# A change to a kernel

A Trainium2 kernel in raw Bass. Each change is traced through the code before it is run; then its result is given, and at the end why.

## The inputs

From the reference program:

~~~python
D_MODEL = 1024
BATCH = 1
SEQ = 512
DEPTH = 2
MIX_WIDTH = D_MODEL
POOL_WIDTH = MIX_WIDTH // 4
POOL_WINDOWS = (2, 4, 8, 16)
POOL_GROUPS = len(POOL_WINDOWS)
POOL_GROUP_DIM = POOL_WIDTH // POOL_GROUPS
HEAD_DIM = 64
ATTN_WIDTH = MIX_WIDTH - POOL_WIDTH
N_HEADS = ATTN_WIDTH // HEAD_DIM
DILATED_PATTERNS = ((128, 1), (512, 4), (2048, 16))
ROPE_THETA = 500000.0
ROPE_DIM = HEAD_DIM // 4
D_FF = 2816
IN_PROJ_WIDTH = POOL_WIDTH + 3 * ATTN_WIDTH
NORM_EPS = 1e-6
MASK_VALUE = -1e30
DEPTH_2 = 1
D_MIX = D_MODEL
D_A = D_MIX // 2
D_B = D_MIX - D_A
H_A = D_A // HEAD_DIM
H_B = D_B // HEAD_DIM
N_KV = 2
GQA = H_B // N_KV
D_KV = N_KV * HEAD_DIM
CHUNK = 128
CMP_BLOCK = 32
CMP_STRIDE = 16
CMP_HIDDEN = 256
SEL_BLOCK = 64
N_SELECT = 16
WINDOW = 512
Q_BLOCK = 128
N_GATES = 3
D_IN = 2 * D_A + D_B + 6 * D_KV + N_GATES * H_B
D_FF_2 = int(math.ceil(8 * D_MODEL / 3 / 256)) * 256
EPS = 1e-6
NEG = -1e30
FORCE = 1e4
_first_inputs = second_inputs
def setup_inputs(seed=0):
    out = dict(first_inputs(seed))
    for name, value in second_inputs(seed + 1).items():
        if name != "x":
            out[name + "_2"] = value
    return out
def setup_inputs(seed=0):
    import zlib
    import numpy as np
    out = dict(_drawn_inputs(seed))
    spreads = {}
    factors = {}
    for name, (base, spread) in spreads.items():
        noise = np.random.default_rng([zlib.crc32(name.encode()), seed]).standard_normal(out[name].shape)
        drawn = base * np.exp(spread * noise) if base else spread * noise
        out[name] = __import__('jax').numpy.asarray(drawn.astype(out[name].dtype))
    for name, factor in factors.items():
        out[name] = (out[name] * factor).astype(out[name].dtype)
    return out
~~~

## The kernel

This version passes the check below. Parts that the changes do not touch are left out, as marked.

~~~python
from contextlib import ExitStack
import numpy as np
import concourse.bass as bass
from concourse import mybir
F32 = mybir.dt.float32
F32R = mybir.dt.float32r
I32 = mybir.dt.int32
ALU = mybir.AluOpType
ACT = mybir.ActivationFunctionType
P = 128
T = 512
D = 1024
KT = D // P
DEPTH = 2
DFF = 2816
FT = DFF // P
NQ = T // P
HD = 64
EPS = 1e-6
SCALE = HD ** -0.5
NEG = -1e30
# ... lines 22 to 26 left out
NKV = 2
NCMP = (T - 32) // 16 + 1
CH = 256
NGATE = 24
SLABS = 16
U_FFN = 3 * FT
U_PROJ = 2 + 3 * PAIRS
U_OUT = KT
U_LAYER = 2 * U_FFN + U_PROJ + U_OUT
U_PROJ2 = 18
# ... lines 37 to 43 left out
def shape_constants():
# ... lines 45 to 48 left out
    band = np.where(count > 0, np.log(np.maximum(count, 1)) / SCALE, NEG)
# ... lines 50 to 67 left out
def build(nc, d):
    ctx = ExitStack()
    with ctx:
        def sem(name):
            return ctx.enter_context(nc.semaphore(name))
        def sb(name, shape, dt=F32, at=ctx):
            return at.enter_context(nc.sbuf_tensor(name, shape, dt))
        parts = ExitStack()
        xh = sb("xh", [P, KT, T], F32R, at=parts)
        xl = sb("xl", [P, KT, T], F32R, at=parts)
# ... lines 78 to 86 stand in the diff
        wl = sb("wl", [P, 2, 8, P], F32R)
        sq = sb("sq", [P, 4, T])
        rstd = sb("rstd", [P, T])
        ident = sb("ident", [P, P])
        ones = sb("ones", [P, P])
        gains = sb("gains", [P, DEPTH, 3, KT])
        gains2 = sb("gains2", [P, 4, KT])
# ... lines 94 to 97 left out
        band = sb("band", [P, T + 384], at=block1)
        invcount = sb("invcount", [P, 2, T], at=block1)
        ropecol = sb("ropecol", [P, 4], at=block1)
        poolw = sb("poolw", [P, DEPTH, 2, HD], at=block1)
        poolscale = sb("poolscale", [P, DEPTH, 2], at=block1)
# ... lines 103 to 135 left out
        mix2 = ExitStack()
        gu = sb("gu", [P, 4, T], at=mix2)
# ... lines 138 to 146 left out
        gates = sb("gates", [P, NQ, NGATE], at=mix2)
        vec2 = sb("vec2", [P, 3, 4], at=mix2)
        poscol = sb("poscol", [P, 2, SLABS], at=mix2)
        w2k = sb("w2k", [P, 2, P], at=mix2)
        w2v = sb("w2v", [P, 2, HD], at=mix2)
        kdup = sb("kdup", [P, 2, NKV, T], at=mix2)
# ... lines 153 to 159 stand in the diff
        gv = sb("gv", [P, 4, T], at=comp)
        gvtok = sb("gvtok", [P, 4, NQ, P], at=comp)
        wst = sb("wst", [P, 8, P], at=comp)
        vs2 = sb("vs2", [P, 2, T], at=comp)
        def svt(t):
            return shifted[:, t % 2, :].rearrange("p (c n) -> p c n", c=NQ)
# ... lines 166 to 169 left out
        hid = sb("hid", [P, 2, 2, NKV * NCMP], at=comp)
        comp.close()
        attn2 = ExitStack()
        mh2 = sb("mh2", [P, KT, T], F32R, at=attn2)
        ml2 = sb("ml2", [P, KT, T], F32R, at=attn2)
# ... lines 175 to 182 stand in the diff
        ptc = sb("ptc", [P, 2, T], at=attn2)
        smax2 = sb("smax2", [P, 2, 2], at=attn2)
        sneg2 = sb("sneg2", [P, 2, 2], at=attn2)
        sden2 = sb("sden2", [P, 2, 2], at=attn2)
        srec2 = sb("srec2", [P, 2, 2], at=attn2)
        coef2 = sb("coef2", [P, 2, 2], at=attn2)
# ... lines 189 to 192 left out
        B = [ctx.enter_context(nc.psum_tensor(f"bank{i}", [P, T], F32)) for i in range(8)]
        raw_in = [sem("raw_in0"), sem("raw_in1")]
        x_in = [sem("x_in0"), sem("x_in1")]
        gains_in = sem("gains_in")
        const_in = sem("const_in")
# ... lines 198 to 205 left out
        unit_used = sem("unit_used")
        x_done = sem("x_done")
# ... lines 208 to 211 left out
        xl_done = sem("xl_done")
# ... lines 213 to 250 left out
        evac2 = sem("evac2")
# ... lines 252 to 256 left out
        mean2 = sem("mean2")
# ... lines 258 to 273 left out
        cmp_done = sem("cmp_done")
        v2_mm = sem("v2_mm")
        v2_done = sem("v2_done")
# ... lines 277 to 281 left out
        sv_add = sem("sv_add")
        a_done = sem("a_done")
        norm_mul = sem("norm_mul")
        mh2_done = sem("mh2_done")
        ml2_done = sem("ml2_done")
        stage_open = sem("stage_open")
        staged = sem("staged")
        s2_done = sem("s2_done")
        turn2 = sem("turn2")
        t2_done = sem("t2_done")
# ... lines 292 to 306 left out
        pv2_done = sem("pv2_done")
        hi2_done = sem("hi2_done")
# ... lines 309 to 317 stand in the diff
        def _(sp):
            sp.dma_start(posi[:, :], d["positions"].to_broadcast([P, T])).then_inc(pos_in, 16)
            sp.dma_start(ropecol[:, :], d["c_rope"]).then_inc(pos_in, 16)
            sp.dma_start(x[:, 0:4, :], d["x"][:, 0:4, :]).then_inc(x_in[0], 16)
            def load_pair(pair, e, first):
                if not first:
# ... lines 324 to 332 left out
            for dst, name in ((wst, "ws_2"), (causal, "c_causal"), (tri, "c_tri"), (cmpbias, "c_cmpbias"),
                              (cmpseen, "c_cmpseen"), (wg, "wg_2"), (gateb, "gate_b_2"), (vec2, "vec_2"),
                              (poscol, "pos_2"), (w2v, "w2v_2")):
                sp.dma_start(dst[tuple([slice(None)] * len(dst.shape))], d[name]).then_inc(const2_in, 16)
# ... lines 337 to 352 left out
        def _(pool):
            with pool.Fori(0, U_ALL // 4) as i:
                for e in range(2):
                    for h in range(2):
# ... lines 357 to 361 left out
                        src = raw[:, e, h, :].rearrange("p (k n) -> p k n", k=8)
# ... lines 363 to 368 left out
        def _(pe):
# ... lines 370 to 375 left out
            def split_product(bank, slot, k, rh, rl, start, stop):
                mm = nc.tensor.matmul(bank, wh[:, slot, k, :], rh, start=start, stop=False)
                mm = nc.tensor.matmul(bank, wh[:, slot, k, :], rl, start=False, stop=False)
# ... lines 379 to 387 left out
            def first_unit(ready, u, bank):
                pe.wait_ge(split_done, u + 1)
                for k in range(KT):
                    pe.wait_ge(xl_done, ready * 8 + (k + 1))
                    mm = split_product(bank[:, :], 0, k, xh[:, k, :], xl[:, k, :], k == 0, k == KT - 1)
                mm.then_inc(unit_used, 1)
            def unit_blocks(u, slot, bank, ks, hi=xh, lo=xl):
                for k in ks:
                    if k == 0:
                        pe.wait_ge(split_done, u + 1)
                    mm = split_product(bank[:, :], slot, k, hi[:, k, :], lo[:, k, :], k == 0, k == KT - 1)
                if ks[-1] == KT - 1:
                    mm.then_inc(unit_used, 1)
# ... lines 401 to 430 left out
            def mixer1(l):
# ... lines 432 to 443 left out
                def pair_steps(j, e, more):
# ... lines 445 to 471 left out
                    def values(s):
# ... lines 473 to 478 left out
                        for kt in range(NQ):
                            mm = nc.tensor.matmul(B[7][:, c:c + HD], pt[:, s % 2, kt * P:(kt + 1) * P],
# ... lines 481 to 483 left out
                    for s in range(8):
# ... lines 485 to 493 left out
                        if s in (2, 4) and not more:
# ... lines 495 to 498 left out
                            for h in (0, HD):
                                mm = nc.tensor.matmul(B[t][h:h + HD, :], poolw_now[h:h + HD, t, :],
# ... lines 501 to 539 left out
            u0 = U_BLOCK2
# ... lines 541 to 543 left out
            def gate_products():
                pe.wait_ge(wg_done, 1)
                for k in range(KT):
                    o = B[0][0:NGATE, :]
                    nc.tensor.matmul(o, wgh[:, k, :], xh[:, k, :], start=(k == 0), stop=False)
                    nc.tensor.matmul(o, wgh[:, k, :], xl[:, k, :], start=False, stop=False)
                    mm = nc.tensor.matmul(o, wgl[:, k, :], xh[:, k, :], start=False, stop=(k == KT - 1))
# ... lines 551 to 557 stand in the diff
                tr.then_inc(gate_tr, 1)
            def sum_squares2(n, src, bank):
                for t in range(4):
                    pe.wait_ge(sq2_done, 4 * n + t + 1)
                    mm = nc.tensor.matmul(bank[:, :], ones[:, :], src[:, t, :], start=(t == 0), stop=(t == 3))
                mm.then_inc(ss2_done, 1)
            def hidden(which, bank):
                pe.wait_ge(blk_done, 4 * which + 4)
                pe.wait_ge((w1k_in, w1v_in)[which], 16)
                for s in range(SLABS):
                    mm = nc.tensor.matmul(bank[0:NKV * NCMP, 0:CH], blk[:, which, s, :], w1[:, s, :],
                                          start=(s == 0), stop=(s == SLABS - 1))
                mm.then_inc(hid_mm, 1)
# ... lines 571 to 577 left out
            def compressed_keys():
                pe.wait_ge(hid_done, 1)
                for m in range(2):
                    mm = nc.tensor.matmul(B[2][:, 0:NKV * NCMP], w2k[:, m, :], hid[:, 0, m, :],
                                          start=(m == 0), stop=(m == 1))
                mm.then_inc(cmp_mm, 1)
            def compressed_values():
                pe.wait_ge(hid_done, 2)
                pe.wait_ge(gate_a, 1)
                for kv in range(NKV):
                    for m in range(2):
                        mm = nc.tensor.matmul(B[0][0:NCMP, HD * kv:HD * (kv + 1)],
# ... lines 590 to 592 left out
            def gated_turn(t):
                pe.wait_ge(vn_done, t + 1)
                pe.wait_ge(hid_done, 2)
                if t >= 2:
                    pe.wait_ge(gt_done, t - 1)
                for c in range(NQ):
                    tr = nc.tensor.transpose(B[1 + 2 * (t % 2)][:, c * P:(c + 1) * P], gv[:, t, c * P:(c + 1) * P],
                                             ident[:, :])
                tr.then_inc(gt_mm, 1)
            def spatial(t):
                pe.wait_ge(gt_done, t + 1)
                pe.wait_ge(ws_done, 1)
                pe.wait_ge(gates_done, 1)
                if t >= 2:
                    pe.wait_ge(sv_add, t - 1)
                for h in range(2):
                    for c in range(NQ):
                        mm = nc.tensor.matmul(B[2 * (t % 2)][HD * h:HD * (h + 1), c * P:(c + 1) * P],
                                              gvtok[:, t, c, HD * h:HD * (h + 1)], wst[:, 2 * t + h, :],
                                              start=True, stop=True)
                mm.then_inc(sv_mm, 1)
            def token_values(n):
                pe.wait_ge(evac2, 13 + n)
                pe.wait_ge(gt_done, 3 + n)
                for kt in range(NQ):
                    tr = nc.tensor.transpose(B[1 + 2 * n][:, kt * P:(kt + 1) * P], vs2[:, n, kt * P:(kt + 1) * P],
                                             ident[:, :])
                tr.then_inc(v2_mm, 1)
            between = {
                3: [lambda: hidden(0, B[3])],
# ... lines 623 to 635 stand in the diff
                    pe.wait_ge(evac2, n - 3)
                unit_blocks(u0 + n, n % 2, B[4 + n % 4], range(KT))
                for product in between.get(n, ()):
                    product()
            def turn2_(g, s):
# ... lines 641 to 644 left out
                for c, bank in ((0, B[6]), (1, B[0])):
                    for kt in range(i + 1):
                        tr = nc.tensor.transpose(bank[:, kt * P:(kt + 1) * P], sc2[:, s % 4, c, kt * P:(kt + 1) * P],
                                                 ident[:, :])
                tr.then_inc(tr2_done, 1)
            def compressed_scores(g, hh):
# ... lines 651 to 658 stand in the diff
                for i in range(NQ):
                    tr = nc.tensor.transpose(B[5][0:NCMP, i * P:(i + 1) * P], scc[:, i, :], ident[:, :])
                tr.then_inc(ctr_done, 1)
            def values2(g, s):
                hh, i = s // 4, TILES2[s % 4]
                h = HD * (hh % 2)
# ... lines 665 to 670 stand in the diff
                o = B[7][h:h + HD, i * P:(i + 1) * P]
                for c in range(2):
                    for kt in range(i + 1):
                        nc.tensor.matmul(o, vst[:, c, kt, :], pt2[:, s % 2, c, kt * P:(kt + 1) * P],
                                         start=(c == 0 and kt == 0), stop=False)
# ... lines 676 to 688 stand in the diff
                        nc.tensor.matmul(o, qs2[:, hh, i * P:(i + 1) * P], kh2[:, c, 0:n], start=True, stop=False)
                        mm = nc.tensor.matmul(o, qs2[h:h + HD, hh, i * P:(i + 1) * P], kl2[h:h + HD, c, 0:n],
                                              start=False, stop=True)
                    mm.then_inc(s2_done, 1)
# ... lines 693 to 701 left out
                        compressed_turn(g, s // 4)
                for s in range(16, 17 + LAG2):
                    if s - LAG2 < 16:
# ... lines 705 to 721 stand in the diff
            act.nop().then_inc(cpt_done, 1)
            def squares(prep, m):
# ... lines 724 to 744 left out
            def high_q(pair, e):
                act.wait_ge(rope_done, pair * 2 + 1)
                for a in range(2):
                    r = slice(HD * a, HD * (a + 1))
                    nc.scalar.activation(qs[r, e, a, :], qk[r, 0, :], ACT.Copy).then_inc(qk_hi, 1)
# ... lines 750 to 816 left out
            def root_of(n):
                act.wait_ge(mean2, n + 1)
                nc.scalar.activation(rstd2[:, :], rstd2[:, :], ACT.Sqrt).then_inc(root2, 1)
# ... lines 820 to 823 left out
            def hidden_copy(which, bank):
                act.wait_ge(hid_tr, which + 1)
                nc.scalar.activation(hid[:, which, :, :],
                                     bank[:, CH:CH + 2 * HD].rearrange("p (m n) -> p m n", m=2)[:, :, 0:NKV * NCMP],
                                     ACT.Copy).then_inc(hid_done, 1)
# ... lines 829 to 832 left out
            for t in range(4):
                act.wait_ge(gelu_done, t + 1)
                nc.scalar.activation(oall[:, t, :], gv[:, t, :], ACT.Square).then_inc(sq2_done, 1)
# ... lines 836 to 842 left out
            gelu(7, gu[:, 3, :])
            act.wait_ge(gate_a, 1)
            nc.scalar.activation(qall[0:NGATE, 0, :], qall[0:NGATE, 0, :], ACT.Sigmoid, bias=gateb[:, 0:1])\
                .then_inc(gate_b, 1)
            for t in range(4):
# ... lines 848 to 862 stand in the diff
                    nc.scalar.activation(mh2[:, base + t, :], src[:, t, :], ACT.Copy).then_inc(mh2_done, 1)
            normed(1, gu, oall, 0)
            def copy_turn2(g, s):
# ... lines 866 to 869 left out
                for c, bank in ((0, B[6]), (1, B[0])):
                    nc.scalar.activation(pt2[:, s % 2, c, 0:n], bank[:, 0:n], ACT.Copy).then_inc(pte2_done, 1)
            def compressed_exp(g, hh):
                act.wait_ge(ct_done, g * 4 + (hh + 1))
                nc.scalar.activation(scc[:, :, :], scc[:, :, :], ACT.Exp, scale=SCALE).then_inc(ce_done, 1)
            def compressed_copy(g, hh):
                act.wait_ge(ctr_done, g * 4 + (hh + 2))
                if hh >= 2:
# ... lines 878 to 889 stand in the diff
                    if s >= LAG2:
                        copy_turn2(g, s - LAG2)
                    act.wait_ge(neg2_done, g * 16 + (s + 1))
                    for c in range(2):
                        src = sc2[:, s % 4, c, 0:n]
                        nc.scalar.activation(src, src, ACT.Exp, bias=sneg2[:, s % 2, c:c + 1], scale=SCALE,
# ... lines 896 to 912 left out
        def _(dve):
            V = nc.vector
            dve.nop().then_inc(t_done, 2)
            dve.nop().then_inc(ml_done, 1)
            dve.nop().then_inc(otok_done, 1)
            dve.nop().then_inc(sq_used, 4)
            dve.nop().then_inc(t2_done, 4)
            dve.nop().then_inc(o2_done, 1)
# ... lines 921 to 932 left out
            V.tensor_scalar(k[:, :], a[:, :], 1.0 / TURN, MAGIC, ALU.mult, ALU.add).then_inc(tables_done, 1)
            dve.wait_ge(tables_done, 1)
            V.tensor_scalar(k[:, :], k[:, :], -MAGIC, None, ALU.add).then_inc(tables_done, 1)
            for n, c in enumerate((C1, C2, C3)):
                dve.wait_ge(tables_done, 2 + n)
                V.scalar_tensor_tensor(a[:, :], k[:, :], -c, a[:, :], ALU.mult, ALU.add).then_inc(tables_done, 1)
# ... lines 939 to 941 left out
            V.tensor_scalar(k[:, :], a[:, :], TURN / 4, None, ALU.add).then_inc(trig, 1)
# ... lines 943 to 945 left out
            V.tensor_tensor(k[:, :], k[:, :], cosr[:, :], ALU.add).then_inc(trig, 1)
            dve.wait_ge(trig, 6)
            V.tensor_scalar(k[:, :], k[:, :], PI, -PI, ALU.min, ALU.max).then_inc(trig, 1)
# ... lines 949 to 956 stand in the diff
            V.tensor_scalar(sin[:, :], sin[:, :], ropecol[:, 3:4], None, ALU.mult).then_inc(tables_done, 1)
            dve.wait_ge(tables_done, 7)
            def inverse_rms(prep, bank):
                V.tensor_scalar(rstd[:, :], bank[:, :], 1.0 / D, EPS, ALU.mult, ALU.add).then_inc(mean_done, 1)
# ... lines 961 to 963 left out
            def norm(prep, number, bank):
                dve.wait_ge(sq_done, prep * 8 + 2)
                V.tensor_tensor(rstd[:, :], sq[:, 0, :], sq[:, 1, :], ALU.add).then_inc(sq_used, 2)
                for m in range(2, KT):
                    dve.wait_ge(sq_done, prep * 8 + (m + 1))
                    dve.wait_ge(sq_used, prep * 8 + (m + 4))
                    V.tensor_tensor(rstd[:, :], rstd[:, :], sq[:, m % 4, :], ALU.add).then_inc(sq_used, 1)
                dve.wait_ge(ss_done, number + 1)
                inverse_rms(prep, bank)
            def low_part(ready, m, g):
# ... lines 974 to 986 stand in the diff
                    low_part(ready, KT - 1, g(KT - 1))
            def feed_forward(n):
                def evacuate(f, e):
                    if not isinstance(f, int):
                        dve.wait_ge(act_done, f + (n * FT - 1))
                    for j, dst in ((0, gn), (1, un)):
                        dve.wait_ge(unit_used, f * 2 + (ffn_unit[0] + (j + 3)))
                        V.tensor_tensor(dst[:, e, :], B[2 * e + j][:, :], rstd[:, :], ALU.mult)\
                            .then_inc(gu_evac, 1)
                def finish(f, e, at):
# ... lines 997 to 1004 left out
                    V.tensor_tensor(lo, un[:, e, :], h.bitcast(F32), ALU.subtract).then_inc(act_done, 1)
# ... lines 1006 to 1008 left out
                with dve.Fori(1, FT // 2) as i:
                    evacuate(i * 2, 0)
                    finish(i * 2 - 1, 1, bass.ds(i * 2 - 1, 1))
                    evacuate(i * 2 + 1, 1)
                    finish(i * 2, 0, bass.ds(i * 2, 1))
                finish(FT - 1, 1, FT - 1)
            ffn_unit = [0]
            def down_done(n, u0):
# ... lines 1017 to 1022 stand in the diff
                dve.wait_ge(pool_step, ps + 2)
                def rope(pair, which, u, bank, part=None):
                    n = pair * 2 + which
                    if part != 1:
                        dve.wait_ge(unit_used, u + 3)
# ... lines 1028 to 1032 left out
                    if part != 0:
                        dve.wait_ge(rope_a, n * ROPE_READS + ROPE_READS)
                        dve.nop().then_inc(proj_read, 1)
# ... lines 1036 to 1074 left out
                add, mul, sub = ALU.add, ALU.mult, ALU.subtract
# ... lines 1076 to 1147 left out
            with dve.Fori(0, DEPTH) as l:
# ... lines 1149 to 1163 left out
                uo = l * U_LAYER + (U_FFN + U_PROJ)
# ... lines 1165 to 1178 left out
            u0 = U_BLOCK2
# ... lines 1180 to 1182 left out
            V.tensor_tensor(wgl[:, :, :], wg[:, :, :], wgh[:, :, :].bitcast(F32), ALU.subtract).then_inc(wg_done, 1)
# ... lines 1184 to 1186 left out
            def bank(n):
                dve.wait_ge(unit_used, u0 + n + 3)
                return B[4 + n % 4]
            def scaled(n, dst, last):
                V.tensor_tensor(dst, bank(n)[:, :], rstd[:, :], ALU.mult).then_inc(last, 1)
            def inverse_rms2(n, b, width):
                dve.wait_ge(ss2_done, n + 1)
                V.tensor_scalar(rstd2[:, :], b[:, :], 1.0 / width, EPS, ALU.mult, ALU.add).then_inc(mean2, 1)
                dve.wait_ge(root2, n + 1)
                V.reciprocal(rstd2[:, :], rstd2[:, :]).then_inc(rstd2_done, 1)
                dve.wait_ge(rstd2_done, n + 1)
            def normalised_v():
# ... lines 1199 to 1203 left out
            def gate_sums():
                dve.wait_ge(gate_mm, 1)
                V.tensor_tensor(qall[0:NGATE, 0, :], B[0][0:NGATE, :], rstd[0:NGATE, :], ALU.mult).then_inc(gate_a, 1)
            def gate_columns():
                dve.wait_ge(gate_tr, 1)
                V.tensor_copy(gates[:, :, :], B[0][:, 0:NQ * NGATE].rearrange("p (i n) -> p i n", i=NQ))\
# ... lines 1210 to 1216 stand in the diff
                V.tensor_copy(vcall[0:NCMP, :, :], B[0][0:NCMP, 0:NKV * HD].rearrange("p (a n) -> p a n", a=NKV))\
                    .then_inc(cmp_done, 1)
            def gated(t):
                dve.wait_ge(gelu_done, 8)
                dve.wait_ge(sv_mm, t + 1)
                if t >= 2:
                    dve.wait_ge(a_done, t - 1)
                V.tensor_tensor(svt(t), B[2 * (t % 2)][:, :].rearrange("p (c n) -> p c n", c=NQ),
# ... lines 1225 to 1233 stand in the diff
                if 2 <= n < 6:
                    scaled(n, gv[:, n - 2, :], gelu_in)
# ... lines 1236 to 1268 left out
                elif n >= 14:
                    scaled(n, qall[:, n - 14, :], half2)
                    halves[0] += 1
                    dve.wait_ge(half2, halves[0])
                else:
                    scaled(n, gu[:, n - 6, :], gelu_in)
                    dve.wait_ge(gelu_in, n - 1)
# ... lines 1276 to 1294 stand in the diff
            def compressed_max(g, hh):
# ... lines 1296 to 1302 stand in the diff
                dve.wait_ge(ct_step, H * 2 + 2)
                V.tensor_tensor(scc[:, :, :], scc[:, :, :], wide(cmax[:, :]), ALU.subtract).then_inc(ct_done, 1)
            def compressed_normalise(g, hh):
                H = g * 4 + hh
                dve.wait_ge(ce_done, H + 1)
                V.reduce_sum(cden[:, :], scc[:, :, :], mybir.AxisListType.X).then_inc(cn_step, 1)
# ... lines 1309 to 1311 left out
                V.tensor_tensor(cden[:, :], cden[:, :], gst[:, :, 0, hh], ALU.mult).then_inc(cn_step, 1)
                dve.wait_ge(cn_step, H * 4 + 3)
                V.tensor_tensor(scc[:, :, :], scc[:, :, :], wide(cden[:, :]), ALU.mult).then_inc(cn_step, 1)
# ... lines 1315 to 1345 stand in the diff
                    G = g * 16 + s
                    dve.wait_ge(exp2_done, G * 2 + 2)
                    V.reciprocal(srec2[:, par, :], sden2[:, par, :]).then_inc(rec2_done, 1)
                    dve.wait_ge(rec2_done, G + 1)
                    V.tensor_tensor(coef2[:, par, :], srec2[:, par, :], gst[:, i, 1:3, hh], ALU.mult)\
# ... lines 1351 to 1355 left out
                def output2(t2, done):
                    dve.wait_ge(pv2_done, done)
                    V.tensor_scalar(oall[:, bass.ds(g * 2 + t2, 1), :].rearrange("p a t -> p (a t)"), B[7][:, :],
                                    1.0, None, ALU.mult).then_inc(o2_done, 1)
                for s in range(16):
# ... lines 1361 to 1366 left out
                    dve.nop().then_inc(turn2, 1)
                    for c in range(2):
                        V.tensor_tensor_reduce(sc2[:, s % 4, c, 0:n], B[1 + 2 * c + par][:, 0:n], tri[:, off:off + n],
                                               1.0, -3.0e38, ALU.add, ALU.max, smax2[:, par, c:c + 1])\
                            .then_inc(t2_done, 1)
                    dve.wait_ge(t2_done, G * 2 + 6)
# ... lines 1373 to 1378 stand in the diff
                        compressed_max(g, s // 4)
                    if s % 4 == 1 and s > 4:
                        compressed_normalise(g, s // 4)
                    if s == 8 + LAG2:
                        output2(0, g * 16 + 10)
                normalise2(15)
                output2(1, g * 16 + 18)
# ... lines 1386 to 1392 stand in the diff
            updates(1.0, down_done(4, uo + U_OUT))
            dve.wait_ge(sq_used, 10 * 8 + 4)
            inverse_rms(9, B[0])
            for m in range(KT):
                V.scalar_tensor_tensor(x[:, m, :], x[:, m, :], gains2[:, 3, m:m + 1], rstd[:, :], ALU.mult, ALU.mult)\
# ... lines 1398 to 1434 left out
        "gains": tiles(np.stack([a["ffn1_norm"], a["mix_norm"], a["ffn2_norm"]], 1)),
        "gains2": tiles(np.stack([a["final_norm"], a["norm_mix_w_2"][0], a["norm_ffn_w_2"][0], a["final_norm_w_2"]])),
        "poolw": a["pool_w"].reshape(DEPTH, 2, P, HD).transpose(2, 0, 1, 3),
        "poolscale": tiles(a["pool_scale"]),
# ... lines 1439 to 1463 left out
~~~

## The check

Each version is built for the chip and then run in the instruction-level simulator with its race detector on. The run must end, and the outputs must be finite and agree with the reference within bounds. A version can fail by a data race, a semaphore race, a deadlock, NaN or inf, wrong values, a read of memory that it has not written, or a refusal by the build. The simulator fills memory that was never written with NaN and refuses most reads of bytes that still belong to an earlier tile. The race detector takes semaphore waits and drains, with what follows from them, as order. Queue order serves between TensorE's matmuls and transposes, except in the row-tile case below; on another engine it does not order a compute instruction's write after an earlier compute instruction's read, whatever the distance. It also counts as data races, when nothing orders them, two engines on one PSUM bank and 32-partition quadrant, reads included; two matmuls from different row tiles of one tiling mode into one bank and quadrant; and two Pool instructions in which different Q7 cores both read or both write the same 16 partitions, the cores being counted from each operand's start partition. A wait on an engine's compute instruction covers its earlier compute instructions. Most reads of SBUF or PSUM bytes last written under another tensor's name are refused, padding included.

## Change 1, to the kernel above

~~~diff
--- before.py
+++ after.py
@@ -78,9 +78,8 @@
         parts.close()
         sc2 = sb("sc2", [P, 4, 2, T])
         pt2 = sb("pt2", [P, 2, 2, T])
-        kst = sb("kst", [P, 2, T])
         vst = sb("vst", [P, 2, NQ, HD])
-        parts_rest = sb("parts_rest", [P, T])
+        parts_rest = sb("parts_rest", [P, 3, T])
         x = sb("x", [P, KT, T])
         raw = sb("raw", [P, 2, 2, 8 * P])
         wh = sb("wh", [P, 2, 8, P], F32R)
@@ -153,7 +152,7 @@
         vall = sb("vall", [P, 2, NQ, P], at=mix2)
         qall = sb("qall", [P, 4, T], at=mix2)
         oall = sb("oall", [P, 4, T], at=mix2)
-        kcall = sb("kcall", [P, NKV, NCMP], at=mix2)
+        kcall = sb("kcall", [P, NKV, NCMP + 1], at=mix2)
         vcall = sb("vcall", [P, NKV, HD], at=mix2)
         rstd2 = sb("rstd2", [P, T], at=mix2)
         comp = ExitStack()
@@ -175,8 +174,8 @@
         qs2 = sb("qs2", [P, 4, T], F32R, at=attn2)
         kh2 = sb("kh2", [P, 2, T], F32R, at=attn2)
         kl2 = sb("kl2", [P, 2, T], F32R, at=attn2)
-        qst = sb("qst", [P, 2, T], at=attn2)
-        kcst = sb("kcst", [P, NCMP], at=attn2)
+        kch = sb("kch", [P, NCMP + 1], F32R, at=attn2)
+        kcl = sb("kcl", [P, NCMP + 1], F32R, at=attn2)
         vcst = sb("vcst", [P, HD], at=attn2)
         gst = sb("gst", [P, NQ, 3, 4], at=attn2)
         scc = sb("scc", [P, NQ, NCMP], at=attn2)
@@ -309,9 +308,10 @@
         lo2_done = sem("lo2_done")
         o2_done = sem("o2_done")
         fin_done = sem("fin_done")
-        N_CONST = 7
+        N_CONST = 5
         N_CONST2 = 14
-        STAGED = 9
+        STAGED = 4
+        LOW_PARTS = 7
         LAYER_COPIES = 3
         block = ctx.enter_context(nc.Block())
         @block.sync
@@ -551,7 +551,7 @@
                 mm.then_inc(gate_mm, 1)
             def gate_turn():
                 pe.wait_ge(gate_b, 1)
-                pe.wait_ge(cmp_done, 2)
+                pe.wait_ge(cmp_done, 3)
                 for i in range(NQ):
                     tr = nc.tensor.transpose(B[0][:, NGATE * i:NGATE * (i + 1)], qall[0:NGATE, 0, i * P:(i + 1) * P],
                                              ident[0:NGATE, 0:NGATE])
@@ -623,13 +623,12 @@
                 5: [gate_products, lambda: hidden_turn(0, B[3])],
                 7: [lambda: hidden(1, B[1]), lambda: pe.wait_ge(hid_done, 1), lambda: sum_squares2(0, oall, B[3])],
                 8: [compressed_keys, lambda: hidden_turn(1, B[1])],
-                9: [compressed_values],
-                10: [lambda: gated_turn(0), lambda: gated_turn(1)],
-                11: [lambda: gated_turn(2), lambda: gated_turn(3), gate_turn],
-                12: [lambda: spatial(0), lambda: spatial(1)],
-                13: [lambda: spatial(2), lambda: spatial(3)],
-                14: [lambda: token_values(0), lambda: token_values(1)],
-                16: [lambda: pe.wait_ge(sv_add, 3), lambda: sum_squares2(1, oall, B[0])],
+                9: [compressed_values, lambda: gated_turn(0), lambda: gated_turn(1)],
+                10: [lambda: gated_turn(2), lambda: gated_turn(3), gate_turn],
+                11: [lambda: spatial(0), lambda: spatial(1)],
+                12: [lambda: spatial(2), lambda: spatial(3)],
+                14: [lambda: pe.wait_ge(sv_add, 3), lambda: sum_squares2(1, oall, B[0]),
+                     lambda: token_values(0), lambda: token_values(1)],
             }
             for n in range(2, U_PROJ2):
                 if n >= 4:
@@ -651,8 +650,10 @@
                 h = HD * (hh % 2)
                 pe.wait_ge(cpt_done, g * 4 + (hh + 1))
                 for i in range(NQ):
-                    mm = nc.tensor.matmul(B[5][:, NCMP * i:NCMP * (i + 1)], qst[h:h + HD, hh // 2, i * P:(i + 1) * P],
-                                          kcst[h:h + HD, :], start=True, stop=True)
+                    o = B[5][:, (NCMP + 1) * i:(NCMP + 1) * (i + 1)]
+                    nc.tensor.matmul(o, qs2[:, hh, i * P:(i + 1) * P], kch[:, :], start=True, stop=False)
+                    mm = nc.tensor.matmul(o, qs2[h:h + HD, hh, i * P:(i + 1) * P], kcl[h:h + HD, :],
+                                          start=False, stop=True)
                 mm.then_inc(cs_done, 1)
             def compressed_turn(g, hh):
                 pe.wait_ge(cp_done, g * 4 + (hh + 1))
@@ -665,6 +666,8 @@
                 G = g * 16 + s
                 if s % 8 == 0:
                     pe.wait_ge(o2_done, g * 2 + (s // 8 + 1))
+                if s == 0:
+                    pe.wait_ge(staged, (g + 1) * STAGED)
                 if s % 4 == 0:
                     pe.wait_ge(cpt_done, g * 4 + (hh + 2))
                 pe.wait_ge(pte2_done, G * 2 + 4)
@@ -676,13 +679,14 @@
                 nc.tensor.matmul(o, vcst[0:NCMP, :], ptc[0:NCMP, hh % 2, i * P:(i + 1) * P],
                                  start=False, stop=True).then_inc(pv2_done, 1)
             with pe.Fori(0, NKV) as g:
-                pe.wait_ge(staged, (g + 1) * STAGED)
+                pe.wait_ge(lo2_done, g * LOW_PARTS + 4)
                 compressed_scores(g, 0)
-                pe.wait_ge(lo2_done, (g + 1) * 6)
                 for s in range(16):
                     hh, i, par = s // 4, TILES2[s % 4], s % 2
                     h = HD * (hh % 2)
                     n = P * (i + 1)
+                    if s % 4 == 0 and s > 0:
+                        pe.wait_ge(lo2_done, g * LOW_PARTS + (4 + hh))
                     pe.wait_ge(t2_done, g * 32 + (2 * s + 2))
                     for c in range(2):
                         o = B[1 + 2 * c + par][:, 0:n]
@@ -705,17 +709,23 @@
                         turn2_(g, s - LAG2)
                     values2(g, s - LAG2 - 1)
             sum_squares2(2, gu, B[1])
-            pe.wait_ge(ml2_done, 8)
-            for m in range(KT):
-                unit_blocks(u0 + (U_PROJ2 + m), m % 2, B[m], range(KT), mh2, ml2)
+            for m in (2, 3):
+                unit_blocks(u0 + (U_PROJ2 + m - 2), m % 2, B[m], range(4), mh2, ml2)
+            for k in range(4, KT):
+                pe.wait_ge(ml2_done, k + 1)
+                unit_blocks(u0 + U_PROJ2, 0, B[2], [k], mh2, ml2)
+            unit_blocks(u0 + (U_PROJ2 + 1), 1, B[3], range(4, KT), mh2, ml2)
+            for m in range(2, KT):
+                unit_blocks(u0 + (U_PROJ2 + m), m % 2, B[(m + 2) % KT], range(KT), mh2, ml2)
             feed_forward(4, 8, 7, u0 + (U_PROJ2 + U_OUT))
             for m in range(KT):
                 square_sum(9, m, B[0])
         @block.scalar
         def _(act):
-            act.dma_start(gains[:, :, :, :], d["gains"]).then_inc(gains_in, 16)
-            for dst, name in ((ones, "c_ones"), (ident, "c_ident"), (band, "c_band"), (invcount, "c_invcount"),
-                              (poolw, "poolw"), (poolscale, "poolscale"), (gains2, "gains2")):
+            for dst, name in ((gains, "gains"), (poolw, "poolw"), (poolscale, "poolscale")):
+                act.dma_start(dst[tuple([slice(None)] * len(dst.shape))], d[name]).then_inc(gains_in, 16)
+            for dst, name in ((ones, "c_ones"), (ident, "c_ident"), (gains2, "gains2"), (band, "c_band"),
+                              (invcount, "c_invcount")):
                 act.dma_start(dst[tuple([slice(None)] * len(dst.shape))], d[name]).then_inc(const_in, 16)
             act.nop().then_inc(pte_done, 2)
             act.nop().then_inc(pte2_done, 2)
@@ -848,15 +858,16 @@
                 act.wait_ge(gt_mm, t + 1)
                 nc.scalar.activation(gvtok[:, t, :, :], B[1 + 2 * (t % 2)][:, :].rearrange("p (c n) -> p c n", c=NQ),
                                      ACT.Copy).then_inc(gt_done, 1)
-            for n in range(2):
-                act.wait_ge(v2_mm, n + 1)
-                nc.scalar.activation(vall[:, n, :, :], B[1 + 2 * n][:, :].rearrange("p (k n) -> p k n", k=NQ), ACT.Copy)\
-                    .then_inc(v2_done, 1)
             def normed(n, src, scratch, base):
                 for t in range(4):
                     if n == 1:
                         act.wait_ge(a_done, t + 1)
                     nc.scalar.activation(scratch[:, t, :], src[:, t, :], ACT.Square).then_inc(sq2_done, 1)
+                if n == 1:
+                    for c in range(2):
+                        act.wait_ge(v2_mm, c + 1)
+                        nc.scalar.activation(vall[:, c, :, :], B[1 + 2 * c][:, :].rearrange("p (k n) -> p k n", k=NQ),
+                                             ACT.Copy).then_inc(v2_done, 1)
                 root_of(n)
                 for t in range(4):
                     act.wait_ge(norm_mul, 4 * (n - 1) + t + 1)
@@ -878,12 +889,19 @@
                     act.wait_ge(pv2_done, g * 16 + (4 * (hh - 1) + 2))
                 nc.scalar.activation(ptc[0:NCMP, hh % 2, :], B[5][0:NCMP, :], ACT.Copy).then_inc(cpt_done, 1)
             with act.Fori(0, NKV) as g:
-                act.wait_ge(staged, (g + 1) * STAGED)
+                act.wait_ge(evac2, U_PROJ2)
+                act.wait_ge(cmp_done, 3)
+                act.wait_ge(t2_done, g * 32 + 4)
+                act.nop().then_inc(stage_open, 1)
+                nc.scalar.activation(kch[:, :], kcall[:, bass.ds(g, 1), :].rearrange("p a t -> p (a t)"), ACT.Copy)\
+                    .then_inc(hi2_done, 1)
                 for n in range(2):
-                    nc.scalar.activation(kh2[:, n, :], kst[:, n, :], ACT.Copy).then_inc(hi2_done, 1)
+                    nc.scalar.activation(kh2[:, n, :], kdup[:, n, bass.ds(g, 1), :].rearrange("p a t -> p (a t)"),
+                                         ACT.Copy).then_inc(hi2_done, 1)
                 for hd in range(4):
                     r = slice(HD * (hd % 2), HD * (hd % 2 + 1))
-                    nc.scalar.activation(qs2[r, hd, :], qst[r, hd // 2, :], ACT.Copy).then_inc(hi2_done, 1)
+                    nc.scalar.activation(qs2[r, hd, :], qall[r, bass.ds(g * 2 + hd // 2, 1), :]
+                                         .rearrange("p a t -> p (a t)"), ACT.Copy).then_inc(hi2_done, 1)
                 compressed_exp(g, 0)
                 for s in range(16):
                     n = P * (TILES2[s % 4] + 1)
@@ -949,8 +967,7 @@
             for half in range(2):
                 dve.wait_ge(x_in[half], 16)
                 dve.nop().then_inc(x_done, KT // 2)
-            dve.wait_ge(gains_in, 16)
-            dve.wait_ge(const_in, 16 * N_CONST)
+            dve.wait_ge(gains_in, 16 * 3)
             dve.wait_ge(trig_act, 2)
             V.tensor_scalar(cos[:, :], cos[:, :], ropecol[:, 1:2], ropecol[:, 2:3], ALU.mult, ALU.add)\
                 .then_inc(tables_done, 1)
@@ -974,13 +991,13 @@
                 dve.wait_ge(xh_done, ready * 8 + (m + 1))
                 V.scalar_tensor_tensor(xl[:, m, :], x[:, m, :], g, xh[:, m, :].bitcast(F32), ALU.mult, ALU.subtract)\
                     .then_inc(xl_done, 1)
-            def update(m, factor, sem_, value):
+            def update(m, factor, sem_, value, first=0):
                 dve.wait_ge(sem_, value)
-                V.scalar_tensor_tensor(x[:, m, :], B[m][:, :], factor, x[:, m, :], ALU.mult, ALU.add)\
+                V.scalar_tensor_tensor(x[:, m, :], B[(m + first) % KT][:, :], factor, x[:, m, :], ALU.mult, ALU.add)\
                     .then_inc(x_done, 1)
-            def updates(factor, done, ready=None, g=None):
+            def updates(factor, done, ready=None, g=None, first=0):
                 for m in range(KT):
-                    update(m, factor, *done(m))
+                    update(m, factor, *done(m), first)
                     if g is not None and m >= 1:
                         low_part(ready, m - 1, g(m - 1))
                 if g is not None:
@@ -1017,6 +1034,7 @@
                 return lambda m: (acc_done, n * 7 + (m + 1)) if m < KT - 1 else (unit_used, u0 + (U_FFN + 2))
             def mixer1(l):
                 u0 = l * U_LAYER + U_FFN
+                dve.wait_ge(const_in, 16 * N_CONST)
                 V.tensor_tensor(cosr[:, :], cos[:, :], rstd[:, :], ALU.mult).then_inc(pool_step, 1)
                 V.tensor_tensor(sinr[:, :], sin[:, :], rstd[:, :], ALU.mult).then_inc(pool_step, 1)
                 ps = l * POOL_OPS
@@ -1210,7 +1228,8 @@
                     .then_inc(gates_done, 1)
             def compressed_keys():
                 dve.wait_ge(cmp_mm, 1)
-                V.tensor_copy(kcall[:, :, :], B[2][:, 0:NKV * NCMP].rearrange("p (a n) -> p a n", a=NKV))\
+                V.memset(kcall[:, :, NCMP:NCMP + 1], 0.0).then_inc(cmp_done, 1)
+                V.tensor_copy(kcall[:, :, 0:NCMP], B[2][:, 0:NKV * NCMP].rearrange("p (a n) -> p a n", a=NKV))\
                     .then_inc(cmp_done, 1)
             def compressed_values():
                 dve.wait_ge(cmp_mm, 2)
@@ -1225,9 +1244,19 @@
                                 bsb[:, t:t + 1, :].to_broadcast([P, NQ, P]), ALU.add).then_inc(sv_add, 1)
                 dve.wait_ge(sv_add, t + 1)
                 V.tensor_tensor(gu[:, t, :], gu[:, t, :], shifted[:, t % 2, :], ALU.mult).then_inc(a_done, 1)
+            def normed(n, src, base):
+                for t in range(4):
+                    V.scalar_tensor_tensor(src[:, t, :], src[:, t, :], vec2[:, n, t:t + 1], rstd2[:, :],
+                                           ALU.mult, ALU.mult).then_inc(norm_mul, 1)
+                for t in range(4):
+                    dve.wait_ge(norm_mul, 4 * (n - 1) + t + 1)
+                    dve.wait_ge(mh2_done, 4 * (n - 1) + t + 1)
+                    V.tensor_tensor(ml2[:, base + t, :], src[:, t, :], mh2[:, base + t, :].bitcast(F32), ALU.subtract)\
+                        .then_inc(ml2_done, 1)
             beside = {
-                6: [gate_sums], 7: [normalised_v], 9: [compressed_keys], 10: [compressed_values], 11: [gate_columns],
-                12: [lambda: gated(0)], 13: [lambda: gated(1)], 14: [lambda: gated(2)], 15: [lambda: gated(3)],
+                6: [gate_sums], 7: [normalised_v], 9: [compressed_keys], 10: [compressed_values, gate_columns],
+                11: [lambda: gated(0)], 12: [lambda: gated(1)], 13: [lambda: gated(2), lambda: gated(3)],
+                15: [lambda: inverse_rms2(1, B[0], 512), lambda: normed(1, gu, 0)],
             }
             halves = [0]
             for n in range(U_PROJ2):
@@ -1276,19 +1305,8 @@
                 dve.nop().then_inc(evac2, 1)
                 for work in beside.get(n, ()):
                     work()
-            def normed(n, src, base):
-                for t in range(4):
-                    V.scalar_tensor_tensor(src[:, t, :], src[:, t, :], vec2[:, n, t:t + 1], rstd2[:, :],
-                                           ALU.mult, ALU.mult).then_inc(norm_mul, 1)
-                for t in range(4):
-                    dve.wait_ge(norm_mul, 4 * (n - 1) + t + 1)
-                    dve.wait_ge(mh2_done, 4 * (n - 1) + t + 1)
-                    V.tensor_tensor(ml2[:, base + t, :], src[:, t, :], mh2[:, base + t, :].bitcast(F32), ALU.subtract)\
-                        .then_inc(ml2_done, 1)
-            inverse_rms2(1, B[0], 512)
-            normed(1, gu, 0)
             dve.wait_ge(gates_done, 1)
-            dve.wait_ge(cmp_done, 2)
+            dve.wait_ge(cmp_done, 3)
             dve.wait_ge(v2_done, 2)
             def wide(v):
                 return v.rearrange("p (i a) -> p i a", a=1).to_broadcast([P, NQ, NCMP])
@@ -1296,7 +1314,7 @@
                 H = g * 4 + hh
                 dve.wait_ge(cs_done, H + 1)
                 dve.wait_ge(ctr_done, H + 1)
-                V.tensor_tensor(scc[:, :, :], B[5][:, 0:NQ * NCMP].rearrange("p (i n) -> p i n", i=NQ),
+                V.tensor_tensor(scc[:, :, :], B[5][:, 0:NQ * (NCMP + 1)].rearrange("p (i n) -> p i n", i=NQ)[:, :, 0:NCMP],
                                 cmpbias[:, :, :], ALU.add).then_inc(ct_step, 1)
                 dve.wait_ge(ct_step, H * 2 + 1)
                 V.reduce_max(cmax[:, :], scc[:, :, :], mybir.AxisListType.X).then_inc(ct_step, 1)
@@ -1315,31 +1333,29 @@
                 dve.wait_ge(cn_step, H * 4 + 4)
                 V.tensor_tensor(scc[:, :, :], scc[:, :, :], cmpseen[:, :, :], ALU.mult).then_inc(cp_done, 1)
             with dve.Fori(0, NKV) as g:
+                dve.wait_ge(hi2_done, g * LOW_PARTS + 1)
+                V.tensor_tensor(kcl[:, :], kcall[:, bass.ds(g, 1), :].rearrange("p a t -> p (a t)"),
+                                kch[:, :].bitcast(F32), ALU.subtract).then_inc(lo2_done, 1)
+                for n in range(2):
+                    dve.wait_ge(hi2_done, g * LOW_PARTS + (n + 2))
+                    V.tensor_tensor(kl2[:, n, :], kdup[:, n, bass.ds(g, 1), :].rearrange("p a t -> p (a t)"),
+                                    kh2[:, n, :].bitcast(F32), ALU.subtract).then_inc(lo2_done, 1)
+                def low_queries(hd):
+                    a = hd % 2
+                    r, o = slice(HD * a, HD * (a + 1)), slice(HD * (1 - a), HD * (2 - a))
+                    dve.wait_ge(hi2_done, g * LOW_PARTS + (hd + 4))
+                    V.tensor_tensor(qs2[o, hd, :], qall[r, bass.ds(g * 2 + hd // 2, 1), :].rearrange("p a t -> p (a t)"),
+                                    qs2[r, hd, :].bitcast(F32), ALU.subtract).then_inc(lo2_done, 1)
+                low_queries(0)
                 dve.wait_ge(pv2_done, g * 16 + 2)
-                dve.nop().then_inc(stage_open, 1)
-                for n in range(2):
-                    V.tensor_copy(kst[:, n, :], kdup[:, n, bass.ds(g, 1), :].rearrange("p a t -> p (a t)"))\
-                        .then_inc(staged, 1)
-                    V.tensor_copy(vst[:, n, :, :], vall[:, n, :, bass.ds(g * HD, HD)]).then_inc(staged, 1)
-                    V.tensor_copy(qst[:, n, :], qall[:, bass.ds(g * 2 + n, 1), :].rearrange("p a t -> p (a t)"))\
-                        .then_inc(staged, 1)
-                V.tensor_copy(kcst[:, :], kcall[:, bass.ds(g, 1), :].rearrange("p a t -> p (a t)")).then_inc(staged, 1)
+                V.tensor_copy(gst[:, :, :, :], gates[:, :, :].rearrange("p i (n h) -> p i n h", n=3)
+                              [:, :, :, bass.ds(g * 4, 4)]).then_inc(staged, 1)
                 V.tensor_copy(vcst[0:NCMP, :], vcall[0:NCMP, bass.ds(g, 1), :].rearrange("p a t -> p (a t)"))\
                     .then_inc(staged, 1)
-                V.tensor_copy(gst[:, :, :, :], gates[:, :, :].rearrange("p i (n h) -> p i n h", n=3)
-                              [:, :, :, bass.ds(g * 4, 4)]).then_inc(staged, 1)
+                for n in range(2):
+                    V.tensor_copy(vst[:, n, :, :], vall[:, n, :, bass.ds(g * HD, HD)]).then_inc(staged, 1)
                 dve.wait_ge(staged, (g + 1) * STAGED)
                 compressed_max(g, 0)
-                for n in range(2):
-                    dve.wait_ge(hi2_done, g * 6 + (n + 1))
-                    V.tensor_tensor(kl2[:, n, :], kst[:, n, :], kh2[:, n, :].bitcast(F32), ALU.subtract)\
-                        .then_inc(lo2_done, 1)
-                for hd in range(4):
-                    a = hd % 2
-                    r, o = slice(HD * a, HD * (a + 1)), slice(HD * (1 - a), HD * (2 - a))
-                    dve.wait_ge(hi2_done, g * 6 + (hd + 3))
-                    V.tensor_tensor(qs2[o, hd, :], qst[r, hd // 2, :], qs2[r, hd, :].bitcast(F32), ALU.subtract)\
-                        .then_inc(lo2_done, 1)
                 def normalise2(s):
                     i, par, hh = TILES2[s % 4], s % 2, s // 4
                     n = P * (i + 1)
@@ -1373,6 +1389,8 @@
                     V.tensor_scalar(sneg2[:, par, :], smax2[:, par, :], -SCALE, None, ALU.mult).then_inc(neg2_done, 1)
                     if s == 0:
                         compressed_normalise(g, 0)
+                    if 1 <= s <= 3:
+                        low_queries(s)
                     if s >= 1:
                         normalise2(s - 1)
                     if s % 4 == 0 and s > 0:
@@ -1386,7 +1404,7 @@
             inverse_rms2(2, B[1], 512)
             normed(2, oall, 4)
             uo = U_BLOCK2 + U_PROJ2
-            updates(1.0, lambda m: (unit_used, uo + m + 3), 7, lambda m: gains2[:, 2, m:m + 1])
+            updates(1.0, lambda m: (unit_used, uo + m + 3), 7, lambda m: gains2[:, 2, m:m + 1], 2)
             norm(8, 7, B[7])
             ffn_unit[0] = uo + U_OUT
             feed_forward(4)
~~~

### Trace

1. Hunks in order.
- SBUF: `kst` removed, `parts_rest` becomes [P,3,T], `kcall` gains a column, `kch`/`kcl` replace `qst`/`kcst`.
- Constants: N_CONST 5, STAGED 4, LOW_PARTS 7.
- `gate_turn` waits cmp_done 3; the `between` table moves products earlier.
- `compressed_scores` uses split operands and 32 columns per tile in B[5].
- `values2` takes the `staged` wait; PE waits on lo2_done in three places.
- The output projection goes to banks (m+2)%8, with units 0 and 1 begun before ml2 is complete.
- ACT splits the constant loads between gains_in and const_in, moves the `vall` copies into `normed`, and reads kcall/kdup/qall directly.
- DVE moves the const_in wait into `mixer1`; `update` gains `first`; `compressed_keys` adds a memset.
- DVE `normed(1)` moves to unit 15, staging shrinks, and `low_queries(1..3)` are spread over s=1..3.
- The `updates` call before `norm(8, 7, B[7])` passes first=2.

2. Space. Old sc2 16384 + pt2 8192 + kst 4096 + vst 2048 + parts_rest 2048 = 32768 bytes. New 16384 + 8192 + 2048 + 6144 = 32768, equal to the xh and xl that they overlay. vst now lies 8 KiB into xl. DVE writes it after waiting on unit_used for all 18 units, so PE has finished reading xl.

3. Group counts. hi2_done per group: kch 1, kh2 2, qs2 4, which is 7. lo2_done: kcl 1, kl2 2, queries 4, which is 7. PE waits 7g+4, reached after `low_queries(0)`; at s=4, 8, 12 it waits 7g+5, +6, +7, matching `low_queries(1..3)` at DVE s=1..3. `staged` counts gst, vcst and two vst, so 4. The counts agree. The call site of `compressed_scores(g, 1..3)` is left out, so its place relative to the s%4 wait cannot be checked.

4. Does ACT overwrite kch, kh2 and qs2 for g=1 too early? It waits `t2_done, g * 32 + 4` = 36, being the initial 4 plus 32. DVE gives these after it has waited for the scores and, at s=12, for cs_done 4. The old readers are finished.

5. Are ACT's new sources written? kcall: cmp_done is 2 from keys (memset, copy) and 1 from values, and ACT waits 3. The padding column is covered by the memset under its own name. qall and kdup: evac2 18 follows the half2 wait at unit 17, and that wait covers DVE's earlier writes. The kdup writing lines are left out. The operand shapes fit: 32 columns per tile, 128 in B[5], read back as 0:31.

6. `between`/`beside` reorder, searching for a cycle. PE 9: `gated_turn(0)` and `(1)` need vn_done (DVE 7) and hid_done 2. PE 10: `gated_turn(2)` needs gt_done 1, for which ACT first needs `gelu(7)`, from DVE unit 9. `gate_turn` needs cmp_done 3 from DVE 10, before that unit's `gate_columns`. PE 11: spatial(0), (1) need gates_done from DVE 10. PE 12: spatial(3) needs sv_add 2 from DVE 12, which needs sv_mm 2 from PE 11. PE 14 needs sv_add 3 and squares after a_done 4, from DVE 13. DVE 15 needs ss2_done 2 and root2 2; ACT's root comes after v2_mm 2 from PE 14. No cycle appears.

7. mh2/ml2 overlay gv, gvtok, wst and vs2. ml2[0:4] covers wst and vs2 (bytes 16384 to 24576 if comp starts where attn2 does). vs2 is read last by `token_values`; ACT waits v2_mm 2 before the mh2 copies, and DVE waits mh2_done before writing ml2. That order is held.

8. Banks at the start of attention. B[1] and B[3] are read by the `vall` copies; DVE's `wait_ge(v2_done, 2)` precedes every lo2_done, on which PE waits. B[0] was read by `inverse_rms2(1, B[0])`, also before. These are safe.

9. gains_in now has three DMAs and DVE waits 48. The DMA page of the Trainium skill warns that partial counts from several DMAs on one semaphore do not tell which landed. Any other waiter on gains_in is in left-out lines, so this remains an unseen risk.

10. Output projection. Units 18 and 19 go to B[2] and B[3] with k=0..3; ml2[0:4] predates the lo2_done that PE waited on. k=4..7 wait ml2_done 5..8. unit_used is incremented only at k=7, first for unit 18 and then for 19, so the order holds. m=2..7 go to B[4..7], B[0], B[1]. B[1]'s mean is read before ml2_done 5. `update(m)` reads `B[(m + first) % KT]`, the same bank. Values match.

11. Who writes those banks next? Before, update 0 read B[0] and update 1 read B[1]; now B[0] is read by update 6 and B[1] by update 7. In the FFN that follows, DVE's `evacuate(f, e)` reads `B[2 * e + j]`, so the first gate unit (f=0, j=0) is in B[0]. On PE, `first_unit` opens with `pe.wait_ge(xl_done, ready * 8 + (k + 1))` and at k=0 issues start=True. With ready=7 that wait is 57.

12. When does xl_done reach 57? In `updates`, `low_part(ready, m - 1, ...)` runs after `update(m)`, so 57 comes after updates 0 and 1. In the old numbering those had read B[0] and B[1], which made the wait sufficient. Now they have read B[2] and B[3]. Update 6's read of B[0] comes later on DVE, and its low part, xl_done 63 at the latest, is waited for only at k=6. So the k=0 matmul into B[0] is not ordered after the read in `V.scalar_tensor_tensor(x[:, m, :], B[(m + first) % KT][:, :], ...)` with m=6.

13. Does another wait close this? `split_done` follows weights only. unit_used points from PE to DVE, the wrong direction. The norm's sum of squares into B[7] does need DVE's total after all updates, but if it came before the first unit, the per-k xl_done waits would have no use. The FFN body of PE is left out, so the exact call to `first_unit` cannot be read; its signature and the per-k waits indicate that it is this unit. Between TensorE and VectorE only semaphore waits and drains, with what follows from them, order bank accesses, and the Trainium skill's PSUM page counts a TensorE write against a VectorE read on one bank and quadrant as a collision.

14. Second unit in B[1]: by then k=7 has waited xl_done 64, after update 7. Ordered. B[2] and B[3] come later. Only B[0] is exposed.

15. Weighing. Staging, aliases and counts close. The riskiest is the first FFN matmul into B[0] against update 6's read. In simulated time the read may well happen first, so values could survive, but no wait orders the pair, and the race detector goes by waits. The gains_in question is second and unseen. The forecast is a data race on PSUM bank 0 at the start of the last feed-forward.

Verdict before the run: it fails with a data race (chance of passing: 19 in 100).

### Result

The version failed with a data race.

~~~text
PsumBankConflict: PSUM bank conflict (core 0): PE WRITE(bank0) and the earlier DVE READ(bank0) both use PSUM bank 0, partitions 0-31, and nothing orders them: the earlier instruction is DVE instruction #1671 and engine PE is only synchronized with DVE instructions through #1662.
Prior Instruction I-7845 : DVE TensorScalarPtr wait:S[unit_used]>=347 out=[dt.float32@x_set+3072:[[4096, 128], [1, 512]]] in=[dt.float32@bank0_set:[[512, 128], [1, 512]], 1, dt.float32@x_set+3072:[[4096, 128], [1, 512]]] op0=AluOpType.mult reverse0=False op1=AluOpType.add reverse1=False apply_transpose=False is_tensor_scalar_addr=False is_scalar_tensor_tensor=True is_tensor_tensor_scan=False negate_second_output=False  update:S[x_done]++1
Current Instruction I-4035 :  PE Matmult wait:S[xl_done]>=57 out=[dt.float32@bank0_set:[[512, 128], [1, 512]]] in=[dt.float32r@xh_set:[[4096, 128], [1, 512]], dt.float32r@wh_set:[[2048, 128], [1, 128]]] start_tensor_calc=True stop_tensor_calc=False tile_size=(128, 128) tile_position=(0, 0) 
~~~

## Trying a fix

Steps 11 and 12 found this fault: the PE matmul into bank 0 waits only for `xl_done` 57, nine DVE instructions before update 6's bank 0 read, #1671 against #1662. The repair needs a PE wait for `low_part` 5, count 62.

~~~diff
--- before.py
+++ after.py
@@ -718,4 +718,5 @@
             for m in range(2, KT):
                 unit_blocks(u0 + (U_PROJ2 + m), m % 2, B[(m + 2) % KT], range(KT), mh2, ml2)
+            pe.wait_ge(xl_done, 7 * 8 + 6)
             feed_forward(4, 8, 7, u0 + (U_PROJ2 + U_OUT))
             for m in range(KT):
~~~

`low_part(ready, 5, ...)` follows `update(6)` on DVE and raises `xl_done` to 62, so bank 0 has been read when the feed-forward starts. DVE's updates need only projection units that PE has already issued, so no cycle is visible. Bank 1, read by update 7, should be covered by the wait for 64 at k=7, if the left-out body fills it after `first_unit`. A later fault may still be hidden, but the code that follows is mostly unchanged. Chance of passing: 88 in 100.

The patched version passed the check.

The run confirms that waiting for 62 orders the bank 0 read; it was not run on a chip. The patch cures the fault by holding back the matmuls at k=0 to 4 until count 62. They all go to bank 0, so with these banks they must follow update 6's read. The wait for 62 is not the only repair: if B[0] went to projection unit 0 or 1, with `update` reading the same bank, its read would again come before count 57. "DVE's updates need only projection units" leaves out that count 62 also needs ACT, by `dve.wait_ge(xh_done, ready * 8 + (m + 1))`. Bank 1's order rests on left-out lines.

## Why change 1 failed

The deciding rule, that a wait on an engine's compute instruction covers that one and its earlier compute instructions, comes from the check's text. Before change 1, update 0 read B[0] ahead of low part 0, so the first wait protected the bank. The Trainium skill's PSUM page says a TensorE write meeting a VectorE read in one bank and quadrant raises PSUM_COLLISION and mostly corrupts the read, so the result on a chip can be wrong.

The trace in hindsight. The forecast was right, with the right pair; steps 11 and 12 decided it.

Step 12's "is waited for only at k=6" is literally true of low part 6, but that is not the first cover. Update 6 precedes low part 5, so the k=5 wait for `xl_done` 62 already orders the read. The k=0 gap stands. Two smaller slips do not touch the verdict. Step 1 counts three places where PE waits on lo2_done, while the diff shows two. Step 11 says `first_unit` opens with the xl_done wait, but its first line is `pe.wait_ge(split_done, u + 1)`, which orders nothing against update 6.

Step 13 guessed that `first_unit` opens the feed-forward, since its PE body is left out; the failing PE instruction's wait bears it out. Steps 3 and 5 noted left-out lines, and step 14 also leans on the unseen body. The gains_in doubt of step 9 concerns left-out lines that the patch does not touch. The patched version passed a check that also looks for semaphore races, and DVE's own wait for 48 is the full count of the three DMAs.

To carry over. When a change rotates which PSUM bank each update reads, recheck the next matmul into each bank: some wait before it must still come after that bank's reader in its new place in the update order. The same holds for any engine's next access to a bank and quadrant that another engine has used.
